# A change to a kernel

A Trainium2 kernel in raw Bass. Each change is traced through the code before it is run; then its result is given, and at the end why.

## The inputs

From the reference program:

~~~python
D_MODEL = 1024
BATCH = 1
SEQ = 256
DEPTH = 2
CHUNK = 64
Q_BLOCK = 128
PLE_DIM = 256
D_FF = 2816
CONV_DIM = 512
CONV_GROUPS = 8
CONV_K = 3
N_HEADS = 8
NOPE_DIM = 128
ROPE_DIM = 64
V_DIM = 128
Q_LORA = 384
KV_LORA = 256
ROPE_THETA = 10000.0
EPS = 1e-6
QK_DIM = NOPE_DIM + ROPE_DIM
ATTN_SCALE = QK_DIM ** -0.5
IN_SPLITS = (CONV_DIM, CONV_DIM, CONV_DIM, Q_LORA, KV_LORA, ROPE_DIM, D_MODEL, D_MODEL)
IN_COLS = sum(IN_SPLITS)
GLA_HEADS = 4
GLA_DK = D_MODEL // 2 // GLA_HEADS
GLA_DV = D_MODEL // GLA_HEADS
GLA_GATE_RANK = 16
GLA_TAU = 16.0
GLA_CHUNK = 64
NSA_HEADS = 16
NSA_GROUPS = 4
NSA_HPG = NSA_HEADS // NSA_GROUPS
NSA_HEAD_DIM = D_MODEL // NSA_HEADS
CMP_BLOCK = 32
CMP_STRIDE = 16
CMP_HIDDEN = 256
SLC_BLOCK = 64
SLC_TOP_N = 16
WINDOW = 512
ROPE_THETA_2 = 500000.0
ROT_DIM = NSA_HEAD_DIM // 4
N_EXPERTS = 16
N_EXPERT_GROUPS = 4
EXPERTS_PER_GROUP = N_EXPERTS // N_EXPERT_GROUPS
TOP_K = 2
D_FF_EXPERT = D_MODEL // 4
DN_ALPHA = (2 * DEPTH) ** 0.25
def setup_inputs(seed=0):
    out = dict(first_inputs(seed))
    for name, value in second_inputs(seed + 1).items():
        if name != "x":
            out[name + "_2"] = value
    return out
def setup_inputs(seed=0):
    import zlib
    import numpy as np
    out = dict(_drawn_inputs(seed))
    spreads = {}
    factors = {'nsa_cmp_pe_2': 2.721}
    for name, (base, spread) in spreads.items():
        noise = np.random.default_rng([zlib.crc32(name.encode()), seed]).standard_normal(out[name].shape)
        drawn = base * np.exp(spread * noise) if base else spread * noise
        out[name] = __import__('jax').numpy.asarray(drawn.astype(out[name].dtype))
    for name, factor in factors.items():
        out[name] = (out[name] * factor).astype(out[name].dtype)
    return out
~~~

## The kernel

This version passes the check below. Parts that the changes do not touch are left out, as marked.

~~~python
import math
from contextlib import ExitStack, contextmanager
import numpy as np
import concourse.bass as bass
from concourse import mybir
F32 = mybir.dt.float32
F32R = mybir.dt.float32r
BF16 = mybir.dt.bfloat16
I32 = mybir.dt.int32
ALU = mybir.AluOpType
ACT = mybir.ActivationFunctionType
AX = mybir.AxisListType
P = 128
T = 256
TT = T // P
D = 1024
KD = D // P
DEPTH = 2
# ... lines 19 to 24 left out
EPS, LN_EPS = 1e-6, 1e-5
GH, GDK, GDV, GRANK, GTAU = 4, 128, 256, 16, 16.0
# ... lines 27 to 32 left out
NE, EG = 16, 4
ALPHA = (2 * DEPTH) ** 0.25
# ... lines 35 to 39 left out
SIDE = 256
FF_TRIPS = DFF // SIDE
HB = DFF // P
PER_UNIT = UNIT // P
LAST_IN_UNIT = [[b for b in range(KD) if (HB * b + HB - 1) // PER_UNIT == u] for u in range(FF_TRIPS)]
SLOT = 32
SPARE = T // SLOT - 1
# ... lines 47 to 57 left out
PIECES = [(0, 2), (2, 4), (4, 6), (6, 8)]
# ... lines 59 to 114 left out
    seen = end[None, None, :] <= pos[:, :, None]
# ... lines 116 to 123 left out
    more = np.where(g[None, :, None] < g[:, None, None], SLOT * np.arange(1, SPARE + 1)[None, None], 4.0 * T)
# ... lines 125 to 145 left out
    units = []
# ... lines 147 to 153 left out
        half = ROPE // 2
# ... lines 155 to 198 left out
        for half in range(2):
# ... lines 200 to 241 left out
    def more(self, sem, n=1, tag=""):
        key = sem.name + tag
        self.count[key] = self.count.get(key, 0) + n
        return self.at(sem, tag)
    def at(self, sem, tag=""):
# ... lines 247 to 255 left out
        before = dict(self.count)
# ... lines 257 to 264 left out
def two_blocks(nc, per_trip, stream, expert_sets, consts, masks, smalls, x_in, p_in, pos_in, out):
    n_units = stream.shape[0]
    with ExitStack() as ctx:
        def sb(name, shape, dt=F32):
            return ctx.enter_context(nc.sbuf_tensor(name, shape, dt))
        def sem(name):
            return ctx.enter_context(nc.semaphore(name))
# ... lines 272 to 294 left out
        y_hi, y_lo = y_both[:, 0], y_both[:, 1]
# ... lines 296 to 301 left out
        psa = ctx.enter_context(nc.psum_tensor("psa", [P, 4, 512], F32))
        psd = ctx.enter_context(nc.psum_tensor("psd", [P, 4, 512], F32))
        def psa_of(bank):
            return psa[:, bank, :]
# ... lines 306 to 315 left out
        def const(name):
            o, n = CONST_AT[name]
            return cst[:, o:o + n]
        def small(name):
            o, n = SMALL_AT[name]
            return sml[:, o:o + n]
# ... lines 322 to 324 left out
        ident, ones = const("ident"), const("ones")
# ... lines 326 to 401 left out
        n_tok = x32[:].rearrange("p k t -> p (k t)").rearrange("p (a d) -> p a d", a=TT)
        parts_bn = stats[:, 0:48].rearrange("p (a j s) -> p a j s", a=TT, s=6)
        tok_mv = stats[:, 48:52].rearrange("p (a s) -> p a s", s=2)
        tok_rstd, tok_shift = stats[:, 52:54], stats[:, 54:56]
        rms_by_token = stats[:, 56:58]
        turn_psd = [psd_of(b) for b in range(4)]
# ... lines 408 to 440 left out
        unit_done = sem("unit_done")
# ... lines 442 to 457 left out
        x_ready = sem("x_ready")
# ... lines 459 to 486 left out
        moments_known = sem("moments_known")
        tok_rstd_ready = sem("tok_rstd_ready")
        shift_ready = sem("shift_ready")
        first_normal, second_normal = sem("first_normal"), sem("second_normal")
# ... lines 491 to 496 stand in the diff
        gates_ready, gates_out = sem("gates_ready"), sem("gates_out")
        mix_known = sem("mix_known")
        runs_known = sem("runs_known")
        act_copied, dve_copied = sem("act_copied"), sem("dve_copied")
# ... lines 501 to 506 left out
        quad_out, moe_hid_copied = sem("quad_out"), sem("moe_hid_copied")
        moe_out, moe_out_hi, moe_out_lo = sem("moe_out"), sem("moe_out_hi"), sem("moe_out_lo")
        stored = sem("stored")
        block = ctx.enter_context(nc.Block())
# ... lines 511 to 517 stand in the diff
            return n_tok[:, tt, 512 * half:512 * half + 512].rearrange("p (a t) -> p a t", a=2)
        def hidden_banks(trip):
            return (psd, psa)[trip % 2]
        def output_bank(b):
            return (psa, psd)[b // 4][:, b % 4, :]
        def four(half, acc=psa):
            return acc[:, 2 * half:2 * half + 2, :].rearrange("p a (b t) -> p (a b) t", b=2)
        @block.sync
        def _(sp):
            seen = Seen("sp", per_trip)
            n = DEPTH * LAYER_COLS
            for dst, src in ((sml[:, 0:n], smalls[:, 0:n]), (h[:], x_in)):
                sp.dma_start(dst, src).then_inc(stream_in, 16)
            ring = [0]
            def fetch(at):
                s = ring[0] % SLOTS
                ring[0] += 1
                for c, landed in zip(UNIT_HALVES, (raw_full[s], raw_rest[s])):
                    sp.wait_ge(lo_done, seen.more(lo_done))
                    sp.dma_start(raw[:, s, c], stream[at, :, c]).then_inc(landed, 16)
            def experts(units_before, layer):
                for n in range(SETS):
                    place = n % PLACES
                    if n == 0:
                        sp.wait_ge(lo_done, 2 * (SLOTS + units_before))
                    elif n == 1:
                        sp.wait_ge(unit_done, SLOTS + units_before)
                    elif n >= PLACES:
                        sp.wait_ge(set_done, layer * SETS + n - PLACES + 1)
                    sp.dma_start(moe_w[:, EG * place:EG * place + EG, :].rearrange("p g c -> p (g c)"),
                                 expert_sets[layer * SETS + n]).then_inc(set_in[place], 16)
            dense = n_units - NSA_UNITS
            with seen.loop(sp, "units", dense // SLOTS) as i:
# ... lines 551 to 553 left out
                fetch(j)
            experts(dense, 0)
            sp.wait_ge(set_done, SETS - 2)
            ring[0] += 1
            for j in range(NSA_UNITS):
# ... lines 559 to 566 stand in the diff
        def _(pool):
            n = DEPTH * LAYER_COLS
            pool.wait_ge(stream_in, 32)
            pool.dma_start(cst[:], consts).then_inc(consts_in, 16)
            for dst, src in ((sml[:, n:], smalls[:, n:]), (masks32, masks), (pos1, pos_in), (p_all, p_in)):
# ... lines 572 to 610 left out
        def _(act):
# ... lines 612 to 614 left out
            def step(ins):
                ins.then_inc(act_step, 1)
                act.wait_ge(act_step, seen.more(act_step))
            def split_hi():
# ... lines 619 to 621 left out
                act.wait_ge(unit_done, seen.more(unit_done, tag="slot"))
# ... lines 623 to 649 left out
            def logs_and_powers():
                act.preload_act_table_set("natural_log_exp_and_others")
            def inverse_root(mean_square, features=D, eps=EPS):
# ... lines 653 to 655 left out
                act.activation(rstd[:], rstd[:], ACT.Exp, scale=-0.5).then_inc(rstd_ready, 1)
            def token_norm(i, z, banks, split=False):
                logs_and_powers()
                act.wait_ge(moments_known, seen.more(moments_known))
                step(act.activation(tok_rstd, tok_mv[:, :, 1], ACT.Ln, bias=LN_EPS / ALPHA ** 2))
                act.activation(tok_rstd, tok_rstd, ACT.Exp, scale=-0.5).then_inc(tok_rstd_ready, 1)
                act.wait_ge(shift_ready, seen.more(shift_ready))
                for tt in range(TT):
                    act.activation(normal(tt, 1), z(tt, 1), ACT.Identity, scale=tok_rstd[:, tt:tt + 1],
                                   bias=tok_shift[:, tt:tt + 1]).then_inc(second_normal, 1)
                if i % 2 == 0:
                    act.preload_act_table(ACT.Sigmoid)
                def scale_and_shift(pair_of):
                    act.wait_ge(turned, seen.more(turned, 2))
                    for k in (2 * pair_of, 2 * pair_of + 1):
                        c = i * KD + k
                        ins = act.activation(h[:, k, :], banks[pair_of][:, (k % 2) * T:(k % 2) * T + T], ACT.Identity,
                                             scale=small("ln_g")[:, c:c + 1], bias=small("ln_b")[:, c:c + 1])
                    ins.then_inc(odd_normed, 1)
                    shifted = seen.more(odd_normed)
                    if split:
                        act.wait_ge(odd_normed, shifted)
                def high(j):
                    lo, hi = PIECES[j]
                    act.activation(x_hi[:, lo:hi, :], h[:, lo:hi, :], ACT.Copy).then_inc(xh_ready, 1)
                if not split:
                    scale_and_shift(1)
                    scale_and_shift(3)
                    return
                for j in (0, 2):
                    act.wait_ge(even_normed, seen.more(even_normed))
# ... lines 687 to 692 stand in the diff
                        split_hi()
                    done = seen.more(unit_done, tag="result")
                    if after is not None:
                        act.wait_ge(unit_done, done)
                        after(j)
            def feed_forward(gains, to, ahead=False):
                split_hi()
                inverse_root(psa[:, 3, 0:T])
                act.preload_act_table(ACT.Silu)
                for i in range(FF_TRIPS):
                    acc = hidden_banks(i)
                    act.wait_ge(unit_done, seen.more(unit_done, tag="result"))
# ... lines 705 to 710 left out
                    act.wait_ge(unit_done, seen.more(unit_done, tag="result"))
# ... lines 712 to 724 left out
            def moe(last):
# ... lines 726 to 730 left out
                def silu(i):
# ... lines 732 to 738 left out
                    act.activation(moe_gate[:, q, :], run_banks[e % 2][q][:, 0:SIDE], ACT.Silu).then_inc(moe_silu, 1)
# ... lines 740 to 759 left out
                act.wait_ge(logits_out, seen.more(logits_out))
# ... lines 761 to 793 left out
            def attention(items, probs, probs_t):
                act.preload_act_table(ACT.Exp)
                for t in range(items + 4):
# ... lines 797 to 799 left out
                    if t < items:
                        act.wait_ge(nmax_ready, seen.more(nmax_ready))
                        b = 8 * (t % 4)
                        act.activation(probs[:, t % 3, 0:P], masked[:, t % 4, 0:P], ACT.Exp,
                                       bias=stats[:, b + 2:b + 3], scale=-1.0, accum_out=stats[:, b + 4:b + 5])
                        act.activation(probs[:, t % 3, P:384], masked[:, t % 4, P:384], ACT.Exp,
                                       bias=stats[:, b + 3:b + 4], scale=-1.0,
# ... lines 807 to 815 left out
            for l in range(DEPTH):
# ... lines 817 to 837 left out
                act.activation(g_conv, g_conv, ACT.Sigmoid).then_inc(act_out, 1)
# ... lines 839 to 841 left out
                act.activation(g_mla, g_mla, ACT.Sigmoid).then_inc(act_out, 1)
# ... lines 843 to 854 left out
                units(2, lambda j: act.activation(g_mla[:, 4 * j:4 * j + 4, :], four(j), ACT.Copy).then_inc(gate_out, 1),
                      ahead=1)
# ... lines 857 to 859 left out
                for j in range(4):
# ... lines 861 to 864 left out
                    act.activation(gj, gj, ACT.Sigmoid).then_inc(gate_out, 1)
# ... lines 866 to 880 left out
            act.activation(gla_t, gla_t, ACT.Ln, bias=1.0).then_inc(act_out, 1)
# ... lines 882 to 885 left out
            act.activation(gla_kend, gla_t, ACT.Exp, scale=1.0 / GTAU).then_inc(act_out, 1)
# ... lines 887 to 891 left out
            def head_deviations(half):
                act.wait_ge(stat_done, seen.more(stat_done))
                rs = gla_rs[:, 2 * half:2 * half + 2, :]
                step(act.activation(rs, psd[:, half, :].rearrange("p (b t) -> p b t", b=2), ACT.Ln,
                                    bias=LN_EPS, scale=1.0 / GDV))
                act.activation(rs, rs, ACT.Exp, bias=-math.log(ALPHA), scale=-0.5).then_inc(rstd_ready, 1)
            logs_and_powers()
# ... lines 899 to 901 left out
                if i == 2:
                    head_deviations(0)
            split_x(PIECES[0:2], x32, y_hi)
            head_deviations(1)
# ... lines 906 to 913 stand in the diff
            for a in range(2):
                units(1)
                act.wait_ge(x32_ready, seen.more(x32_ready))
                for i0 in (0, 8):
                    act.activation(by_block(y_hi, a)[:, i0:i0 + 8, 0:60].rearrange("p i (c g) -> p i c g", g=NG),
                                   block_tokens(a, i0), ACT.Copy)
                act.activation(by_block(y_hi, a)[:, :, 60:62], pe_both, ACT.Copy).then_inc(xh_ready, 1)
            units(2)
            act.wait_ge(pe_to_act, seen.more(pe_to_act))
            act.activation(nsa_gates, psd[:, 0, 0:96].rearrange("p (a c) -> p a c", a=2),
                           ACT.Sigmoid).then_inc(mix_known, 1)
# ... lines 925 to 930 left out
            act.activation(nsa_p, nsa_s, ACT.Exp).then_inc(act_out, 1)
# ... lines 932 to 934 left out
            def nsa_exp(t):
                act.wait_ge(nmax_ready, seen.more(nmax_ready))
                act.activation(nsa_probs[:, t % 4, 0:P], nsa_masked[:, t % 4, 0:P], ACT.Exp,
                               bias=nsa_top[:, t % 4, 0:1], scale=-1.0, accum_out=nsa_den[:, t % 4, 0:1])
                act.activation(nsa_probs[:, t % 4, P:384], nsa_masked[:, t % 4, P:384], ACT.Exp,
                               bias=nsa_top[:, t % 4, 1:2], scale=-1.0,
# ... lines 941 to 943 left out
            act.wait_ge(unit_done, seen.more(unit_done, tag="result"))
# ... lines 945 to 950 left out
            for t in range(0, items + 6, 2):
# ... lines 952 to 957 left out
                if t >= 8 and t % 4 == 0:
                    i = (t - 8) // 4
                    act.wait_ge(o_summed, seen.more(o_summed))
                    act.activation(y_hi[:, i, :], psd[:, 2 + i % 2, 0:T], ACT.Copy).then_inc(xh_ready, 1)
                if 0 <= t - 2 < items:
                    act.wait_ge(t_done, seen.more(t_done))
# ... lines 964 to 970 stand in the diff
        def _(dve):
            seen = Seen("dve", per_trip)
            seen.more(unit_done, SLOTS, "result")
            ring = [0]
            def step(ins):
                ins.then_inc(dve_step, 1)
                dve.wait_ge(dve_step, seen.more(dve_step))
            def mark(signal):
                dve.drain().then_inc(signal, 1)
            def settle():
                dve.drain()
            def split_lo():
                s = ring[0] % SLOTS
                ring[0] += 1
                for c in UNIT_HALVES:
                    dve.wait_ge(hi_done, seen.more(hi_done))
                    dve.tensor_tensor(w_lo[:, s, c], raw[:, s, c], w_hi[:, s, c], ALU.subtract).then_inc(lo_done, 1)
            def split_lo_half(half):
                s, c = ring[0] % SLOTS, UNIT_HALVES[half]
                dve.wait_ge(hi_done, seen.more(hi_done))
                dve.tensor_tensor(w_lo[:, s, c], raw[:, s, c], w_hi[:, s, c], ALU.subtract).then_inc(lo_done, 1)
                ring[0] += half
            def split_x(pieces, src, hi, lo, to=0):
                for a, b in pieces:
                    dve.wait_ge(xh_ready, seen.more(xh_ready))
                    dve.tensor_tensor(lo[:, to + a:to + b, :], src[:, a:b, :], hi[:, to + a:to + b, :],
                                      ALU.subtract).then_inc(x_ready, 1)
            def operand_lo(j, gains, to):
# ... lines 999 to 1003 left out
                ins.then_inc(x_ready, 1)
# ... lines 1005 to 1012 left out
            def moments_of(banks_of_piece, j):
                for tt, bank in banks_of_piece:
                    dve.bn_stats(parts_bn[:, tt, j, :], bank)
            def token_norm(i, z, banks, chunks, split=False):
                settle()
                for tt in range(TT):
                    ins = dve.bn_aggr(tok_mv[:, tt, :], parts_bn[:, tt, 0:chunks, :])
                ins.then_inc(moments_known, 1)
                dve.wait_ge(tok_rstd_ready, seen.more(tok_rstd_ready))
                dve.scalar_tensor_tensor(tok_shift, tok_mv[:, :, 0], -1.0, tok_rstd, ALU.mult,
                                         ALU.mult).then_inc(shift_ready, 1)
                for tt in range(TT):
                    dve.tensor_scalar(normal(tt, 0), z(tt, 0), tok_mv[:, tt, 0:1], tok_rstd[:, tt:tt + 1],
                                      ALU.subtract, ALU.mult).then_inc(first_normal, 1)
                g, b = small("ln_g"), small("ln_b")
                for pair_of in (0, 2):
                    dve.wait_ge(turned, seen.more(turned))
                    seen.more(turned)
                    for k in (2 * pair_of, 2 * pair_of + 1):
                        c = i * KD + k
                        ins = dve.tensor_scalar(h[:, k, :], banks[pair_of][:, (k % 2) * T:(k % 2) * T + T],
                                                g[:, c:c + 1], b[:, c:c + 1], ALU.mult, ALU.add)
                    ins.then_inc(even_normed, 1)
                if split:
                    settle()
                    split_x(PIECES, h, x_hi, x_lo)
            def units(n, after, early=False, ahead=None):
                for j in range(n):
                    late_split = early and j == n - 1
                    if not late_split and (ahead is None or j < ahead):
                        split_lo()
                    done = seen.more(unit_done, tag="result")
                    if after is not None:
                        settle()
                        dve.wait_ge(unit_done, done)
                        ins = after(j)
                        if ins is not None:
                            ins.then_inc(evac, 1)
                    if late_split:
                        split_lo()
# ... lines 1053 to 1058 left out
            def feed_forward(gains, to, ahead=False):
# ... lines 1060 to 1080 left out
                def output(b):
# ... lines 1082 to 1085 left out
                    bank, hb = output_bank(b), h[:, b, :]
# ... lines 1087 to 1090 left out
                piece = None
                for u in range(FF_TRIPS):
# ... lines 1093 to 1097 left out
                    if piece is not None:
# ... lines 1099 to 1101 left out
                        piece = None
                    for b in LAST_IN_UNIT[u]:
                        if b % 2 == 1:
                            piece = b // 2
# ... lines 1106 to 1144 left out
            for l in range(DEPTH):
# ... lines 1146 to 1150 left out
                first, second = slice(0, P // 2), slice(P // 2, P)
# ... lines 1152 to 1255 left out
                def residual(j):
                    hj = h[:, 2 * j:2 * j + 2, :]
                    dve.tensor_tensor(hj, hj, pair(j), ALU.add).then_inc(norm_in, 1)
                    if j > 0:
                        operand_lo(j - 1, gain("ffn2"), (y_hi, y_lo))
# ... lines 1261 to 1329 left out
            dve.tensor_tensor(gla_t.rearrange(by_chunk, c=CHUNK),
                              b_c[:, :, CHUNK - 1:CHUNK].broadcast_to([P, n_c, CHUNK]), b_c,
                              ALU.subtract).then_inc(for_act, 1)
# ... lines 1333 to 1383 left out
            def two_heads_normed(half):
                settle()
                wait_rstd()
                for i in (2 * half, 2 * half + 1):
                    for k in range(*PIECES[i]):
                        ins = dve.scalar_tensor_tensor(x32[:, k, :], x32[:, k, :], small("gla_g")[:, k % 2:k % 2 + 1],
# ... lines 1390 to 1393 left out
                dve.tensor_tensor(x32[:, 2 * i:2 * i + 2, :], pair(i), gla_r[:, 2 * i:2 * i + 2, :],
                                  ALU.mult).then_inc(heads_read, 1)
                if i == 2:
                    two_heads_normed(0)
# ... lines 1398 to 1408 stand in the diff
                    v = v.unsqueeze(3) if mine else v.unsqueeze(2)
                    return v.broadcast_to([P, n_x, EG, EG])
                full = slice(0, n_x * EG * EG)
                gt, ge = (t[:, full].rearrange("p (x j i) -> p x j i", j=EG, i=EG) for t in (r_gt, r_ge))
                dve.tensor_tensor(ge, at(score, False), at(score, True), ALU.is_ge)
                step(dve.tensor_tensor(gt, at(score, False), at(score, True), ALU.is_gt))
                lower = const("lower").bitcast(I32).unsqueeze(1).broadcast_to([P, n_x, EG * EG])
# ... lines 1416 to 1418 left out
            def moe(last):
                by_token = "p (a e) -> p a e"
                x_e = "p (x e) -> p x e"
                def tokens_lo(half):
                    c = slice(512 * half, 512 * half + 512)
# ... lines 1424 to 1428 left out
                def hidden(i):
# ... lines 1430 to 1433 left out
                    dve.scalar_tensor_tensor(moe_side[:, q, :], moe_gate[:, q, :], slot_gates[:, q, e:e + 1],
                                             run_banks[e % 2][q][:, SIDE:2 * SIDE], ALU.mult, ALU.mult).then_inc(moe_hid, 1)
# ... lines 1436 to 1443 left out
                def out_lo(half):
                    c = slice(512 * half, 512 * half + 512)
                    for q in range(QUADS):
                        dve.wait_ge(moe_out_hi, seen.more(moe_out_hi))
                        dve.tensor_tensor(y_l[:, q, c], run_banks[half][q], y_h[:, q, c].bitcast(F32),
                                          ALU.subtract).then_inc(moe_out_lo, 1)
                def moments(half):
                    for tt in range(TT):
                        dve.wait_ge(z_done, seen.more(z_done))
                        moments_of([(tt, scatter_banks[2 * half + tt])], half)
                dve.wait_ge(scores_ready, seen.more(scores_ready))
                bias = small("b_router").unsqueeze(1).broadcast_to([P, TT, NE])
# ... lines 1456 to 1463 left out
                step(dve.tensor_tensor(r_place, const("places").rearrange("p (n g) -> p n g", n=2).unsqueeze(2).broadcast_to(
                    [P, 2, TT, EG]), win.unsqueeze(1).broadcast_to([P, 2, TT, EG]), ALU.mult))
# ... lines 1466 to 1630 left out
            dve.tensor_tensor(rows_s, rows_s, top.unsqueeze(2).broadcast_to([P, nrow, 16]),
                              ALU.subtract).then_inc(for_act, 1)
# ... lines 1633 to 1653 left out
            def nsa_scale(t):
                i, branch, side_of = t // 4, t % 4 // 2, t % 2
# ... lines 1656 to 1660 left out
            for t in range(0, items + 6, 2):
# ... lines 1662 to 1664 left out
                if t == 0:
                    split_lo()
# ... lines 1667 to 1674 left out
                    nsa_scale(t)
                if t >= 8 and t % 4 == 0:
                    i = (t - 8) // 4
                    dve.wait_ge(xh_ready, seen.more(xh_ready))
# ... lines 1679 to 1686 stand in the diff
        def _(pe):
            seen = Seen("pe", per_trip)
            seen.more(lo_done, 2 * SLOTS)
            ring = [0]
            pending = []
            def take():
                s = ring[0] % SLOTS
                ring[0] += 1
                pe.wait_ge(lo_done, seen.more(lo_done, 2))
                return s
            def settle(leave=0):
                while len(pending) > leave:
                    signal = pending.pop(0)
                    pe.wait_ge(signal, seen.more(signal))
            def product(out, w, x, first, last, weights_move=False):
                (wh, wl), (xh, xl) = w, x
                for n, (a, b) in enumerate(((wh, xh), (wh, xl), (wl, xh))):
                    lhs, rhs = (b, a) if weights_move else (a, b)
                    ins = pe.matmul(out, lhs, rhs, start=first and n == 0, stop=last and n == 2,
                                    skip_group_check=True)
                return ins
            def parts(s, a, b):
                return w_hi[:, s, a:b], w_lo[:, s, a:b]
            def by_pieces(s, outs, x, ready):
                for piece in PIECES:
                    pe.wait_ge(ready, seen.more(ready))
# ... lines 1713 to 1717 left out
                ins.then_inc(unit_done, 1)
            def columns(outs, nk, x, k0=0, first_wait=(), ready=x_ready):
                s = take()
                n = len(outs)
                if first_wait == STARTS:
                    by_pieces(s, outs, x, ready)
                    return
                for j, out in enumerate(outs):
                    for k in range(nk):
                        if j == 0 and k in first_wait:
                            pe.wait_ge(ready, seen.more(ready))
# ... lines 1729 to 1731 left out
                ins.then_inc(unit_done, 1)
# ... lines 1733 to 1735 left out
            def dense(n, nk, blocks, operand, signal=evac, first_wait=(), k0=0, bank=0,
                      acc=psa, ready=x_ready):
                banks = max(1, blocks // 2)
                for j in range(n):
                    settle(4 // banks - 1)
                    b0 = 2 * ((bank + j * banks) % 4)
                    columns([block_of(b0 + i, acc) for i in range(blocks)], nk, operand, k0,
                            first_wait if j == 0 else (), ready)
                    if signal is not None:
                        pending.append(signal)
# ... lines 1746 to 1752 left out
            def keep_warm(n, bank):
                for _ in range(n):
                    pe.matmul(bank, zero[:, 0:P], zero[:], start=True, stop=True, skip_group_check=True)
            def residual(out, tt, ks, first=False):
                for n, k in enumerate(ks):
# ... lines 1758 to 1778 stand in the diff
                    for tt in range(TT):
                        pe.wait_ge(ready, seen.more(ready))
                        for k in range(4 * half, 4 * half + 4):
                            c = (k % 2) * T + tt * P
                            ins = pe.transpose(banks[k // 2][:, c:c + P], n_tok[:, tt, k * P:k * P + P], ident)
                            if tt == 1 and k % 2 == 1:
                                ins.then_inc(turned, 1)
            def feed_forward(operand=x):
                def gate_up(acc, part, waits=()):
                    def high(j, ks):
                        for k in ks:
                            pe.matmul(acc[:, 2 * part + j, :], parts(s, (2 * k + j) * P, (2 * k + j + 1) * P)[0],
                                      operand[2][:, :, k, :], start=k == 0, stop=False, skip_group_check=True)
# ... lines 1792 to 1797 left out
                    for ks in [range(*piece) for piece in PIECES] if waits else [range(KD)]:
                        if waits:
                            pe.wait_ge(x_ready, seen.more(x_ready))
# ... lines 1801 to 1806 left out
                    ins.then_inc(unit_done, 1)
                scaled, made = seen.at(gate_scaled), seen.at(side_ready)
                for i in range(FF_TRIPS):
# ... lines 1810 to 1813 left out
                    if i == 0:
                        pe.wait_ge(consts_in, 16)
                        stat(psa[:, 3, 0:T], x32, 2, wait=folded)
# ... lines 1817 to 1820 left out
                for u in range(FF_TRIPS):
                    s = take()
                    first, after = PER_UNIT * u, PER_UNIT * u + PER_UNIT
                    for b in range(first // HB, (after - 1) // HB + 1):
                        out = output_bank(b)
                        here = range(max(first, b * HB), min(after, b * HB + HB))
                        for place in here:
# ... lines 1828 to 1833 left out
                            pe.matmul(out, parts(s, at * P, at * P + P)[0], hid_both[:, k], start=k == 0, stop=False,
                                      skip_group_check=True)
                        for place in here:
                            k, at = place - b * HB, place - first
                            ins = pe.matmul(out[:, 0:T], parts(s, at * P, at * P + P)[1], hid_both[:, k, 0, :],
                                            start=False, stop=k == HB - 1, skip_group_check=True)
                        if here[-1] == b * HB + HB - 1 and b < KD - 1:
                            ins.then_inc(bank_done, 1)
                    ins.then_inc(unit_done, 1)
                seen.more(gate_scaled, FF_TRIPS)
                seen.more(side_ready, FF_TRIPS)
# ... lines 1845 to 1859 stand in the diff
                            ins = pe.transpose(token_banks[2 * half + tt][:, k * P:k * P + P],
                                               h[:, 4 * half + k, tt * P:tt * P + P], ident)
                        ins.then_inc(token_out, 1)
                keep_warm(4, psa_of(2))
                pe.wait_ge(group_won, seen.more(group_won))
                n = TT * EG
                pe.matmul(psa[:, 1, 0:n], tri, r_win, start=True, stop=False, skip_group_check=True)
                pe.matmul(psa[:, 1, EG:n], ones, r_win[:, 0:EG], start=False, stop=False, skip_group_check=True)
                for tt in range(TT):
                    ins = pe.matmul(psa[:, 1, n:n + EG], ones, r_win[:, tt * EG:tt * EG + EG], start=False, stop=tt == 1,
                                    skip_group_check=True)
                ins.then_inc(ranked, 1)
                token = (token_h, token_l)
                keep_warm(6, psa_of(2))
                pe.wait_ge(slots_known, seen.more(slots_known))
                def gather(k, i):
                    for tt in range(TT):
                        ins = pe.matmul(gather_banks[k][:, 0:ROWS_OF_QUADS], token[i][:, tt, k * P:k * P + P],
                                        one_hot[:, tt, :], start=tt == 0 and i == 0, stop=tt == 1 and i == 1,
                                        skip_group_check=True)
# ... lines 1880 to 1991 left out
                for e in range(EG):
                    down(1, e)
                    if e == 0:
                        pe.wait_ge(moe_out_lo, seen.more(moe_out_lo, QUADS))
                        for piece in range(4):
                            residual(scatter_banks[piece], piece % 2, range(4 * (piece // 2), 4 * (piece // 2) + 4),
                                     first=True)
# ... lines 1999 to 2009 left out
            def attention(items, scores, lhs_v, probs, probs_t, meanwhile):
# ... lines 2011 to 2024 left out
                def weigh(t):
# ... lines 2026 to 2031 left out
                    pe.matmul(out[:, P:T], v1, probs_t[t % 2][:, T:384], start=False, stop=True,
                              skip_group_check=True).then_inc(pv_done, 1)
# ... lines 2034 to 2048 left out
            for l in range(DEPTH):
# ... lines 2050 to 2070 left out
                for tt in range(TT):
                    for half in range(2):
                        for k in range(2):
                            t0 = slice(tt * P, tt * P + P)
# ... lines 2075 to 2123 left out
            for k in range(KD):
                part = slice(LOW * (k % 4), LOW * (k % 4) + LOW)
                ins = pe.matmul(psd[part, 0, 0:T], w_low[:, k, :], h[:, k, :], start=k < 4, stop=k >= 4,
                                skip_group_check=True)
# ... lines 2128 to 2139 left out
            for m in range(4):
                s = take()
                for k in range(2):
                    kt = 2 * m + k
                    for tt in range(TT):
                        t0 = slice(tt * P, tt * P + P)
# ... lines 2146 to 2151 left out
                ins.then_inc(unit_done, 1)
# ... lines 2153 to 2158 left out
            for i in range(GH):
                for tt in range(TT):
                    t0 = slice(tt * P, tt * P + P)
# ... lines 2162 to 2190 left out
            for i in range(GH):
                for dv in range(2):
                    v0 = i * GDV + dv * P
                    for tt in range(TT):
                        pe.matmul(psa[:, i, dv * T + tt * P:dv * T + tt * P + P], gla_v[:, tt, v0:v0 + P],
                                  gla_scores[:, 2 * i + tt, :], start=dv == 0 and tt == 0, stop=False,
                                  skip_group_check=True)
                    for n in range(1, 4):
                        c = slice(n * CHUNK, (n + 1) * CHUNK)
                        ins = pe.matmul(psa[:, i, dv * T + n * CHUNK:dv * T + (n + 1) * CHUNK],
                                        gla_state[:, i, n - 1, dv * P:dv * P + P], gla_q[:, i, c],
                                        start=False, stop=dv == 1 and n == 3, skip_group_check=True)
                ins.then_inc(pe_to_act, 1)
                if i > 0:
                    head_square_sum(i - 1)
            head_square_sum(GH - 1)
            for bank in range(4):
# ... lines 2208 to 2214 stand in the diff
            w_gates = small("w_gates").rearrange("p (k c) -> p k c", k=KD)
            def mixing_gates(j):
                ready = (even_normed, odd_normed)[j % 2]
                pe.wait_ge(ready, seen.more(ready))
                for k in range(*PIECES[j]):
                    for tt in range(TT):
                        ins = pe.matmul(psd[:, 0, tt * 48:(tt + 1) * 48], h[:, k, tt * P:tt * P + P], w_gates[:, k, :],
                                        start=k == 0 and tt == 0, stop=k == KD - 1, skip_group_check=True)
                return ins
            def first_queries(s, j):
                pe.wait_ge(x_ready, seen.more(x_ready))
                for b in range(2):
                    for k in range(*PIECES[j]):
                        c = (2 * k + b) * P
                        ins = product(block_of(b), parts(s, c, c + P), (x[0][:, k, :], x[1][:, k, :]),
# ... lines 2230 to 2240 left out
            first_queries(s, 3).then_inc(unit_done, 1)
# ... lines 2242 to 2248 left out
            def compressed(kind, m, bank):
# ... lines 2250 to 2255 left out
                ins.then_inc(unit_done, 1)
            settle(2)
            pe.wait_ge(x_ready, seen.more(x_ready))
# ... lines 2259 to 2265 left out
            pe.wait_ge(x_ready, seen.more(x_ready))
# ... lines 2267 to 2314 left out
            for m in range(2):
# ... lines 2316 to 2319 left out
                for k in range(4):
                    kt = 4 * m + k
                    for tt in range(TT):
                        t0 = slice(tt * P, tt * P + P)
                        ins = product(psa[:, tt, :], parts(s, 512 * k, 512 * k + 512),
                                      (x_hi[:, kt, t0], x_lo[:, kt, t0]), kt == 0, kt == KD - 1, True)
                ins.then_inc(unit_done, 1)
# ... lines 2327 to 2360 left out
            for t in range(0, items + 6, 2):
# ... lines 2362 to 2374 left out
                    nsa_turn(t - 2)
                if 0 <= t - 4 < items and t % 4 == 0:
                    nsa_weigh_blocks((t - 4) // 4)
                if t == items + 2:
# ... lines 2379 to 2385 stand in the diff
    import concourse.bacc as bacc
    from concourse.bass_utils import run_bass_kernel_spmd
    a = {name: np.asarray(v) for name, v in inputs.items()}
    def by_feature(m):
# ... lines 2390 to 2404 left out
        out = nc.dram_tensor("result", (P, KD, T), F32, kind="ExternalOutput").ap()
# ... lines 2406 to 2413 left out
~~~

## The check

Each version is built for the chip and then run in the instruction-level simulator with its race detector on. The run must end, and the outputs must be finite and agree with the reference within bounds. A version can fail by a data race, a semaphore race, a deadlock, NaN or inf, wrong values, a read of memory that it has not written, or a refusal by the build. The simulator fills memory that was never written with NaN and refuses most reads of bytes that still belong to an earlier tile.

## Change 1, to the kernel above

~~~diff
--- before.py
+++ after.py
@@ -491,6 +491,7 @@
         turned = sem("turned")
         even_normed, odd_normed = sem("even_normed"), sem("odd_normed")
         token_out, token_hi = sem("token_out"), sem("token_hi")
+        tile_out = sem("tile_out")
         logits_out, tokens_known = sem("logits_out"), sem("tokens_known")
         scores_ready = sem("scores_ready")
         group_won, ranked, slots_known = sem("group_won"), sem("ranked"), sem("slots_known")
@@ -511,7 +512,11 @@
         def pair(bank):
             return psa[:, bank, :].rearrange("p (a t) -> p a t", a=2)
         def projected(tt, half):
-            return psa[:, 2 * half:2 * half + 2, tt * T:tt * T + T]
+            return psa[:, 2 * tt + half, :].rearrange("p (a t) -> p a t", a=2)
+        def projected_block(j, tt):
+            return block_of_bank(psa_of(2 * tt + j // 2), j % 2)
+        def block_of_bank(bank, side_of):
+            return bank[:, side_of * T:side_of * T + T]
         def scattered(tt, half):
             return scatter_banks[2 * half + tt].rearrange("p (a t) -> p a t", a=2)
         def normal(tt, half):
@@ -559,8 +564,8 @@
                 fetch(dense + j)
             experts(dense + NSA_UNITS, 1)
             for half in range(2):
-                sp.wait_ge(even_normed, 2 * 3 + half + 1)
-                sp.wait_ge(odd_normed, 2 * 3 + half + 1)
+                sp.wait_ge(even_normed, 2 * 4 + 2 + half + 1)
+                sp.wait_ge(odd_normed, 2 * 4 + 2 + half + 1)
                 sp.dma_start(out[:, 4 * half:4 * half + 4, :], h[:, 4 * half:4 * half + 4, :]).then_inc(stored, 16)
             sp.wait_ge(stored, 2 * 16)
         @block.gpsimd
@@ -687,6 +692,27 @@
                     high(j)
                     scale_and_shift(j + 1)
                     high(j + 1)
+            def tile_norm(i, tt, z, banks):
+                act.wait_ge(moments_known, seen.more(moments_known))
+                rs = tok_rstd[:, tt:tt + 1]
+                step(act.activation(rs, tok_mv[:, tt, 1:2], ACT.Ln, bias=LN_EPS / ALPHA ** 2))
+                act.activation(rs, rs, ACT.Exp, scale=-0.5).then_inc(tok_rstd_ready, 1)
+                act.wait_ge(shift_ready, seen.more(shift_ready))
+                act.activation(normal(tt, 1), z(tt, 1), ACT.Identity, scale=rs,
+                               bias=tok_shift[:, tt:tt + 1]).then_inc(second_normal, 1)
+                for pair_of in (1, 3):
+                    act.wait_ge(turned, seen.more(turned, 2))
+                    for k in (2 * pair_of, 2 * pair_of + 1):
+                        c, t0 = i * KD + k, (k % 2) * T + tt * P
+                        ins = act.activation(h[:, k, tt * P:tt * P + P], banks[pair_of][:, t0:t0 + P], ACT.Identity,
+                                             scale=small("ln_g")[:, c:c + 1], bias=small("ln_b")[:, c:c + 1])
+                    ins.then_inc(odd_normed, 1)
+                seen.more(odd_normed, 2)
+            def projection_norm(i):
+                logs_and_powers()
+                for tt in range(TT):
+                    tile_norm(i, tt, projected, turn_psd)
+                act.preload_act_table(ACT.Sigmoid)
             def units(n, after=None, ahead=0):
                 for j in range(n):
                     if j >= ahead:
@@ -906,8 +932,8 @@
             split_x(PIECES[2:4], x32, y_hi)
             units(2)
             seen.more(unit_done, 2, "result")
-            token_norm(0, projected, turn_psd)
-            seen.more(even_normed, 2)
+            projection_norm(0)
+            seen.more(even_normed, 4)
             moe(last=False)
             token_norm(1, scattered, turn_rest, split=True)
             units(2)
@@ -964,7 +990,7 @@
                     act.activation(nsa_probs_t[:, (t - 2) % 4], psd[:, 0, 0:384], ACT.Copy).then_inc(pt_ready, 1)
             units(2)
             seen.more(unit_done, 2, "result")
-            token_norm(2, projected, turn_psd)
+            projection_norm(2)
             moe(last=True)
             token_norm(3, scattered, turn_rest)
         @block.vector
@@ -1398,11 +1424,38 @@
             split_x(PIECES[0:2], x32, y_hi, y_lo)
             two_heads_normed(1)
             split_x(PIECES[2:4], x32, y_hi, y_lo)
-            def projected_moments(j):
-                moments_of([(tt, psa[:, j, tt * T:tt * T + T]) for tt in range(TT)], j)
+            def tile_norm(i, tt, z, banks):
+                settle()
+                rs = tok_rstd[:, tt:tt + 1]
+                dve.bn_aggr(tok_mv[:, tt, :], parts_bn[:, tt, 0:2, :]).then_inc(moments_known, 1)
+                dve.wait_ge(tok_rstd_ready, seen.more(tok_rstd_ready))
+                dve.scalar_tensor_tensor(tok_shift[:, tt:tt + 1], tok_mv[:, tt, 0:1], -1.0, rs, ALU.mult,
+                                         ALU.mult).then_inc(shift_ready, 1)
+                dve.tensor_scalar(normal(tt, 0), z(tt, 0), tok_mv[:, tt, 0:1], rs,
+                                  ALU.subtract, ALU.mult).then_inc(first_normal, 1)
+                g, b = small("ln_g"), small("ln_b")
+                for pair_of in (0, 2):
+                    dve.wait_ge(turned, seen.more(turned))
+                    seen.more(turned)
+                    for k in (2 * pair_of, 2 * pair_of + 1):
+                        c, t0 = i * KD + k, (k % 2) * T + tt * P
+                        ins = dve.tensor_scalar(h[:, k, tt * P:tt * P + P], banks[pair_of][:, t0:t0 + P],
+                                                g[:, c:c + 1], b[:, c:c + 1], ALU.mult, ALU.add)
+                    ins.then_inc(even_normed, 1)
+            def projection_norm(i):
+                split_lo()
+                split_lo()
+                seen.more(unit_done, 2, "result")
+                for half in range(2):
+                    dve.wait_ge(tile_out, seen.more(tile_out))
+                    moments_of([(0, psa_of(half))], half)
+                tile_norm(i, 0, projected, turn_psd)
+                for half in range(2):
+                    dve.wait_ge(unit_done, seen.more(unit_done, 2 * half, tag="result"))
+                    moments_of([(1, psa_of(2 + half))], half)
+                tile_norm(i, 1, projected, turn_psd)
             mark(arena_free)
-            units(4, projected_moments, ahead=2)
-            token_norm(0, projected, turn_psd, 4)
+            projection_norm(0)
             def beats(score, n_x, rank):
                 def at(t, mine):
                     v = t[:, 0:n_x * EG].rearrange("p (x e) -> p x e", e=EG)
@@ -1679,8 +1732,7 @@
                     dve.tensor_tensor(y_lo[:, i, :], psd[:, 2 + i % 2, 0:T], y_hi[:, i, :],
                                       ALU.subtract).then_inc(o_done, 1)
             split_lo()
-            units(4, projected_moments, ahead=2)
-            token_norm(2, projected, turn_psd, 4)
+            projection_norm(2)
             moe(last=True)
             token_norm(3, scattered, turn_rest, 2)
         @block.tensor
@@ -1758,21 +1810,54 @@
                     pe.matmul(out[:, n * P:n * P + P], h[:, k, tt * P:tt * P + P], ident,
                               start=first and n == 0, stop=False, is_transpose=True, skip_group_check=True)
             def projected_residual(bank):
-                for tt in range(TT):
-                    residual(psa[:, bank, tt * T:tt * T + T], tt, (2 * bank, 2 * bank + 1), first=tt == 0)
+                tt, half = bank // 2, bank % 2
+                residual(psa_of(bank), tt, range(4 * half, 4 * half + 4), first=True)
+            def projected_tile(s, j, tt, first_wait=(), ready=x_ready):
+                t0 = slice(tt * P, tt * P + P)
+                for k in range(KD):
+                    if k in first_wait:
+                        pe.wait_ge(ready, seen.more(ready))
+                    ins = product(projected_block(j, tt), parts(s, k * SIDE, k * SIDE + SIDE),
+                                  (y_hi[:, k, t0], y_lo[:, k, t0]), False, k == KD - 1, True)
+                return ins
+            def turn_tile(tt, banks):
+                for half, ready in enumerate((first_normal, second_normal)):
+                    pe.wait_ge(ready, seen.more(ready))
+                    for k in range(4 * half, 4 * half + 4):
+                        c = (k % 2) * T + tt * P
+                        ins = pe.transpose(banks[k // 2][:, c:c + P], n_tok[:, tt, k * P:k * P + P], ident)
+                        if k % 2 == 1:
+                            ins.then_inc(turned, 1)
+            def logits(tt):
+                w = small("w_router").rearrange("p (k e) -> p k e", k=KD)
+                for j, piece in enumerate(PIECES):
+                    ready = (even_normed, odd_normed)[j % 2]
+                    pe.wait_ge(ready, seen.more(ready))
+                    for k in range(*piece):
+                        ins = pe.matmul(psd[:, 0, tt * NE:tt * NE + NE], h[:, k, tt * P:tt * P + P], w[:, k, :],
+                                        start=k == 0, stop=k == KD - 1, skip_group_check=True)
+                return ins
             def out_projection(first_wait=(), ready=x_ready, late_residual=False):
-                for j in range(4):
-                    s = take()
-                    if j == 3 and late_residual:
-                        projected_residual(3)
-                    for tt in range(TT):
-                        t0 = slice(tt * P, tt * P + P)
-                        for k in range(KD):
-                            if j == 0 and tt == 0 and k in first_wait:
-                                pe.wait_ge(ready, seen.more(ready))
-                            ins = product(psa[:, j, tt * T:tt * T + T], parts(s, k * SIDE, k * SIDE + SIDE),
-                                          (y_hi[:, k, t0], y_lo[:, k, t0]), False, k == KD - 1, True)
-                    ins.then_inc(unit_done, 1)
+                s = take()
+                projected_tile(s, 0, 0, first_wait, ready)
+                projected_tile(s, 0, 1).then_inc(unit_done, 1)
+                places = []
+                for j in range(1, 4):
+                    places.append(take())
+                    ins = projected_tile(places[-1], j, 0)
+                    if j % 2 == 1:
+                        ins.then_inc(tile_out, 1)
+                if late_residual:
+                    projected_residual(3)
+                for j in range(1, 4):
+                    projected_tile(places[j - 1], j, 1).then_inc(unit_done, 1)
+                    if j == 1:
+                        turn_tile(0, turn_psd)
+                    elif j == 2:
+                        logits(0)
+                keep_warm(10, turn_psd[3])
+                turn_tile(1, turn_psd)
+                logits(1).then_inc(logits_out, 1)
             def token_norm(banks):
                 keep_warm(12, banks[3])
                 for half, ready in enumerate((first_normal, second_normal)):
@@ -1845,15 +1930,7 @@
                 seen.more(hid_ready, FF_TRIPS)
                 seen.more(norm_in, 4)
             def moe():
-                tri, w = const("earlier"), small("w_router").rearrange("p (k e) -> p k e", k=KD)
-                for j, piece in enumerate(PIECES):
-                    ready = (even_normed, odd_normed)[j % 2]
-                    pe.wait_ge(ready, seen.more(ready))
-                    for k in range(*piece):
-                        for tt in range(TT):
-                            ins = pe.matmul(psd[:, 0, tt * NE:tt * NE + NE], h[:, k, tt * P:tt * P + P], w[:, k, :],
-                                            start=k == 0 and tt == 0, stop=k == KD - 1, skip_group_check=True)
-                ins.then_inc(logits_out, 1)
+                tri = const("earlier")
                 for half in range(2):
                     for tt in range(TT):
                         for k in range(4):
@@ -2208,7 +2285,6 @@
                 pe.wait_ge(heads_read, bank + 1)
                 projected_residual(bank)
             out_projection(STARTS)
-            token_norm(turn_psd)
             moe()
             ring[0] += 1
             token_norm(turn_rest)
@@ -2379,7 +2455,6 @@
                     for bank in range(3):
                         projected_residual(bank)
             out_projection((KD - 2, KD - 1), o_done, late_residual=True)
-            token_norm(turn_psd)
             moe()
             token_norm(turn_rest)
 def kernel(**inputs):
~~~

### Trace

1. The hunks in order.
- A semaphore `tile_out` is added.
- `projected(tt, half)` now means psa bank 2*tt+half in full. `projected_block(j, tt)` is bank 2*tt+j//2, columns (j%2)*256 onward.
- SP's final waits become 10+half+1 on `even_normed` and `odd_normed`.
- ACT gains `tile_norm` and `projection_norm`, and its `even_normed` count goes from 2 to 4.
- DVE gains the same pair, replacing `units(4, projected_moments, ahead=2)` and `token_norm`.
- PE gains `projected_tile`, `turn_tile`, `logits` and a reordered `out_projection`. The router matmuls leave `moe`, and two `token_norm(turn_psd)` calls go.

2. Does the new PSUM layout agree between its writers and readers? `projected_residual(bank)` takes tt = bank//2, half = bank%2 and transposes k = 4*half..4*half+3 into four 128-column parts, filling 512 columns.
- Unit j holds features 256j..256j+255. For j=3, tt=0 the place is bank 1, columns 256..511, which is k = 6,7 of half 1, as the residual laid them.
- Only n == 0 of the residual starts the bank, so its later transposes find clear bits and overwrite. The fp32 transposes set the bits, and the products with first=False then add. The Trainium skill's PSUM page states these rules.
- The operand shapes are 128 token columns stationary and 256 moving, legal within one bank.

3. Are the residuals early enough? In GLA all four follow `pe.wait_ge(heads_read, bank + 1)`, before `out_projection`. In NSA banks 0 to 2 precede it, and bank 3 comes at `projected_residual(3)`. Tile 0 uses banks 0 and 1, and `projected_tile(s, 0, 1)` uses bank 2. Bank 3 is first accumulated by j=2, tt=1, after the late residual. That residual still follows the `o_done` waits of j=0 and the fourth `take`. Nothing writes into an unprepared bank.

4. Can the four takes starve the weight ring? Unit 0 is released before units 1, 2 and 3 are taken, and those three are held together until tile 1. ACT's `units(2)` and DVE's two `split_lo()` must therefore finish units 2 and 3 without unit 1 being released. With three or more slots, unit 3 needs at most unit 0's release, which is already issued. With two slots it would need unit 1, and everything would stop. `SLOTS` is in left-out lines. The printed lines do not show two, so this stays the open risk.

5. Do the unit counts balance? DVE formerly split two units in `units(4, ..., ahead=2)`, and now calls `split_lo()` twice. It counted four results; now it counts 2, then `2 * half` gives +0 and +2, again four. The value after +0 covers units 0 and 1, exactly bank 2; after +2 it covers units 2 and 3, bank 3. ACT's `units(2)` and count of 2 stand unchanged.

6. Do the first-tile reads meet PE writes? `tile_out` rises at j=1 (bank 0 complete) and j=3 (bank 1 complete). DVE's `bn_stats` on bank 0 runs beside PE on bank 1; its read of bank 1 runs beside banks 2 and 3. DVE's `normal(0, 0)` reads bank 0 and ACT's `normal(0, 1)` reads bank 1, starting after DVE's `settle()` and `moments_known`. For tile 1 DVE reads bank 2 while PE may write bank 3, and bank 3 only after the fourth `unit_done`. No pair meets in one bank.

7. Statistics. `parts_bn` tile 0 occupies columns 0..11 of the used chunks and tile 1 columns 24..35. `settle()` drains before `bn_aggr`. ACT waits `moments_known`, steps its Ln, and signals `tok_rstd_ready`; DVE waits and signals `shift_ready`; ACT waits that before using `rs` and the shift. Each semaphore rises twice per norm and is waited twice. Every read follows a completed write.

8. Transposes into psd. `turn_tile(0)` raises `turned` at k = 1,3,5,7, so 1..4. DVE waits 1 and 3, ACT 2 and 4; tile 1 gives 5,7 and 6,8. Each reader touches the bank just finished while PE writes the following ones.
- Could `turn_tile(1)` overwrite banks still being read? `logits(0)` waits `even_normed` and `odd_normed` twice each, so all four tile 0 reads are complete.
- The same waits cover `keep_warm(10, turn_psd[3])`, which precedes tile 1's transposes.

9. Do the logits survive in psd bank 0? `logits(0)` writes columns 0..15 after bank 0 has been read. `turn_tile(1)` then writes columns 128..255 and 384..511; a start clears bits, not data, so columns 0..15 keep their sums. `logits(1)` starts at columns 16..31 after DVE has read tile 1 of bank 0. Its start clears the bank's bits, but the finished tile 0 sums need none. `logits_out` rises on the last matmul, and columns 0..31 match the former layout.

10. h and x32. Tile 0's new h is written only after `turned`, and PE's residual reads of h, bank 3's included, are issued before those transposes and complete in order. The normalized tile 0 fills x32 k=0..3. In GLA both readers of x32 in `split_x` are over: DVE waited `xh_ready` on ACT's reads, then drained, and ACT waits DVE's `moments_known` before it writes. Tile 1's products read y_hi and y_lo, which neither norm touches.

11. Removed waits. `moe` lost its `even_normed` and `odd_normed` waits, but `logits(1)` completes them before the h transposes. Its `keep_warm(4, psa_of(2))` follows `first_normal` of tile 1, so DVE's read of bank 2 is over. Expert loads wait for the last `unit_done`, which now follows tile 1 of unit 3, so the weights are not overlaid early.

12. Running totals of `even_normed` and `odd_normed`: 4, 6, 10, 12 after the four norms. PE waits two per `logits` call and two in `mixing_gates`. ACT's count of 4 makes its norm 1 waits 5 and 6. SP waits 11 and 12, covering the half of h it stores.

13. Is there a cycle? PE's `turn_tile(0)` needs DVE and ACT for tile 0, which need only `tile_out` and units 2 and 3 split. `logits(0)` needs their tile 0 outputs, issued before DVE waits for `unit_done` of tile 1. PE then finishes unit 3 and releases DVE. The order is acyclic, apart from the ring depth of step 4.

14. Weighing: no race, stale read or count error was found. The riskiest new access is `turn_tile(1)` and the warm-up overwriting psd banks, closed by the waits in `logits(0)`. A hang from a two-slot ring is the only remaining fault, and no printed line supports it. A pass is expected.

Verdict before the run: it passes the check (chance of passing: 80 in 100).

### Result

The version passed the check. It also gave the right result on a Trainium2 chip.

## Why change 1 passed

A near version failed with a data race:

~~~text
PsumBankConflict: PSUM bank conflict (core 0): PE WRITE(psa) and the earlier DVE READ(psa) both use PSUM bank 1, partitions 0-31, and nothing orders them: the earlier instruction is DVE instruction #1338 and engine PE is only synchronized with DVE instructions through #1337.
Prior Instruction I-5878 : DVE BNStats wait:S[tile_out]>=1 out=[dt.float32@stats_set+6:[[64, 128], [1, 6]]] in=[dt.float32@psa_set+512:[[2048, 128], [1, 256]]] 
[cut]
~~~

From that version to this one (the hunks that bear on the fault; one other is left out):

~~~diff
--- before.py
+++ after.py
@@ -513,5 +513,9 @@
             return psa[:, bank, :].rearrange("p (a t) -> p a t", a=2)
         def projected(tt, half):
-            return psa[:, 2 * half:2 * half + 2, tt * T:tt * T + T]
+            return psa[:, 2 * tt + half, :].rearrange("p (a t) -> p a t", a=2)
+        def projected_block(j, tt):
+            return block_of_bank(psa_of(2 * tt + j // 2), j % 2)
+        def block_of_bank(bank, side_of):
+            return bank[:, side_of * T:side_of * T + T]
         def scattered(tt, half):
             return scatter_banks[2 * half + tt].rearrange("p (a t) -> p a t", a=2)
@@ -1440,18 +1444,14 @@
                     ins.then_inc(even_normed, 1)
             def projection_norm(i):
-                def moments(j, tt):
-                    moments_of([(tt, psa[:, j, tt * T:tt * T + T])], j)
                 split_lo()
-                dve.wait_ge(unit_done, seen.more(unit_done, tag="result"))
-                for tt in range(TT):
-                    moments(0, tt)
                 split_lo()
-                for j in range(1, 4):
+                seen.more(unit_done, 2, "result")
+                for half in range(2):
                     dve.wait_ge(tile_out, seen.more(tile_out))
-                    moments(j, 0)
+                    moments_of([(0, psa_of(half))], half)
                 tile_norm(i, 0, projected, turn_psd)
-                for j in range(1, 4):
-                    dve.wait_ge(unit_done, seen.more(unit_done, tag="result"))
-                    moments(j, 1)
+                for half in range(2):
+                    dve.wait_ge(unit_done, seen.more(unit_done, 2 * half, tag="result"))
+                    moments_of([(1, psa_of(2 + half))], half)
                 tile_norm(i, 1, projected, turn_psd)
             mark(arena_free)
@@ -1811,6 +1811,6 @@
                               start=first and n == 0, stop=False, is_transpose=True, skip_group_check=True)
             def projected_residual(bank):
-                for tt in range(TT):
-                    residual(psa[:, bank, tt * T:tt * T + T], tt, (2 * bank, 2 * bank + 1), first=tt == 0)
+                tt, half = bank // 2, bank % 2
+                residual(psa_of(bank), tt, range(4 * half, 4 * half + 4), first=True)
             def projected_tile(s, j, tt, first_wait=(), ready=x_ready):
                 t0 = slice(tt * P, tt * P + P)
@@ -1818,5 +1818,5 @@
                     if k in first_wait:
                         pe.wait_ge(ready, seen.more(ready))
-                    ins = product(psa[:, j, tt * T:tt * T + T], parts(s, k * SIDE, k * SIDE + SIDE),
+                    ins = product(projected_block(j, tt), parts(s, k * SIDE, k * SIDE + SIDE),
                                   (y_hi[:, k, t0], y_lo[:, k, t0]), False, k == KD - 1, True)
                 return ins
@@ -1845,7 +1845,9 @@
                 for j in range(1, 4):
                     places.append(take())
-                    if j == 3 and late_residual:
-                        projected_residual(3)
-                    projected_tile(places[-1], j, 0).then_inc(tile_out, 1)
+                    ins = projected_tile(places[-1], j, 0)
+                    if j % 2 == 1:
+                        ins.then_inc(tile_out, 1)
+                if late_residual:
+                    projected_residual(3)
                 for j in range(1, 4):
                     projected_tile(places[j - 1], j, 1).then_inc(unit_done, 1)
~~~

The riskiest spot is PSUM banks of `psa` shared by DVE's early statistics and PE's continuing products. `projected_block` returns `psa_of(2 * tt + j // 2)`, so tile 0 fills banks 0 and 1 and tile 1 fills banks 2 and 3. `tile_out` rises after j=1, when bank 0 is complete while PE goes on to bank 1, and after j=3, when bank 1 is complete while PE goes on to banks 2 and 3. For tile 1, DVE reads bank 2 after two of the four unit results and bank 3 after all four.

In the near version bank j held both tiles, as `psa[:, j, tt * T:tt * T + T]`. DVE's BNStats, released by `tile_out` at 1, read 256 columns at `psa_set+512`: bank 1, tile 0. PE later wrote tile 1 of j=1 into columns 256..511 of that bank, likely the named write, and had no wait on the read. Disjoint columns do not help: the PSUM page guards by bank and quadrant, and the message reports the bank.

The kernel before the change used that shared layout safely, because both tiles of a unit were written before its `unit_done` let DVE read.

The trace in hindsight. Step 6 decided it: it places every early read and concurrent write in different banks, with `tile_out` at j=1 and j=3. One statement is false. Step 11 says "Expert loads wait for the last `unit_done`"; set 0 waits only `sp.wait_ge(lo_done, 2 * (SLOTS + units_before))`, and the `unit_done` wait belongs to `n == 1`, which later loads follow on the SP queue. What set 0 overlays is left out. Step 4 rested on the left-out value of `SLOTS`; the pass settles that the ring does not stall. Recounting gives the trace's values: `even_normed` totals 4, 6, 10, 12, SP waits 11 and 12, and `parts_bn` columns 0..11 and 24..35.

To carry over. When a consumer is released part-way through a group of matmuls, check that PE's remaining writes go to another PSUM bank or quadrant than the consumer reads, not merely to other columns of the same bank, or that PE first waits on the read.
